# Transformer layer with gated recurrence, sparse and cross attention, retrieved experts

A Trainium2 kernel in raw Bass, and a series of changes to it. Each change is traced through the code, then its result is given.

The layer runs over two blocks of 128 tokens; the sync queue streams weight units through a ring of three buffers, the tensor engine projects them, and the scalar and vector engines evacuate, normalise and mix the results. For each token 128 expert rows are chosen per block, and the pool queue gathers their U and V rows in the order of `ARRIVALS` into six slots, or twelve buffers from `LATE` on. During the second block's trunk the vector engine interleaves dots of the first block's U rows through `turn`; `gelu` and `gate` then turn those dots into weights in `gates[0]`. The first `SOON` V rows are added by the pool queue itself, `LAG` arrivals after their gather, and the remaining ones by the vector and tensor engines afterwards. Counting semaphores such as `dot_done`, `added`, `gated` and `row_landed` order the queues.

## The inputs

The reference program's inputs, by name, type and shape:

~~~text
x: float32 [1, 256, 2048]
mem: float32 [1, 256, 2048]
w_in: float32 [1, 2048, 16784]
lb_logits: float32 [2, 2048]
hg_norm_g: float32 [1, 2048]
kv_norm_g: float32 [1, 256]
ik_norm_g: float32 [1, 128]
ik_norm_b: float32 [1, 128]
w_uk: float32 [1, 16, 256, 128]
w_uv: float32 [1, 16, 256, 128]
rel_bias: float32 [32, 16]
w_branch_a: float32 [1, 2048, 2048]
w_branch_b: float32 [1, 2048, 2048]
w_mix_out: float32 [1, 2048, 2048]
ln1_g: float32 [1, 2048]
ln1_b: float32 [1, 2048]
w_cq: float32 [1, 2048, 2048]
w_ck: float32 [1, 2048, 2048]
w_cv: float32 [1, 2048, 2048]
w_co: float32 [1, 2048, 2048]
ln2_g: float32 [1, 2048]
ln2_b: float32 [1, 2048]
w_pq: float32 [1, 2048, 2048]
peer_keys: float32 [1, 8, 2, 128, 128]
peer_u: float32 [1, 16384, 2048]
peer_v: float32 [1, 16384, 2048]
ln3_g: float32 [1, 2048]
ln3_b: float32 [1, 2048]
~~~

## The kernel

This version passes the check below. Parts that the changes do not touch are left out, as marked.

~~~python
import math
from contextlib import ExitStack
import numpy as np
import concourse.bass as bass
from concourse import mybir
F32 = mybir.dt.float32
U32 = mybir.dt.uint32
ALU = mybir.AluOpType
ACT = mybir.ActivationFunctionType
AX = mybir.AxisListType
P = 128
D = 2048
SEQ = 256
TB = SEQ // P
KT = D // P
UN = 256
UPM = D // UN
DEPTH = 1
ALPHA = (2.0 * DEPTH) ** 0.25
LN_EPS = 1e-5
RMS_EPS = 1e-6
HEADS = 16
PAIRS = HEADS // 2
CHUNK = 64
NCH = SEQ // CHUNK
AT_DH = 128
IDX_DIM = 128
TOPK = min(256, SEQ // 4)
REL_BUCKETS = 32
REL_MAX_DIST = 128
MEM_HEADS = 4
MEM_DH = D // MEM_HEADS
PEER_HEADS = 8
NKEYS = 128
PK = 16
NE = PEER_HEADS * PK
BATCH = 4
BATCHES = NE // BATCH
PIECES = 4
QUADS = HEADS // 4
RING = 3
SLOTS = 6
HALF = 40
FIRST = 52
SOON = 40
GATED = 112
LAG = 4
MASKED = -1e30
TAKEN = -3e38
C_HQ, C_HF, C_HI, C_HG, C_AQ = 0, D, 2 * D, 3 * D, 4 * D
C_CKV = 5 * D
C_IQ = C_CKV + 256
C_IK = C_IQ + D
IK_COLS = IDX_DIM + HEADS
C_GA = C_IK + IK_COLS
C_GB = C_GA + D
U_CKV, U_IK = 0, 1
U_HG = 2
U_CK = U_HG + 4 * PAIRS
U_IQ = U_CK + UPM
U_GA = U_IQ + UPM
U_AQ = U_GA + 2 * UPM
U_WB = U_AQ + 2 * UPM
U_MIX = U_WB + UPM
U_CV = U_MIX + UPM
U_CQ = U_CV + UPM
U_CO = U_CQ + UPM
U_PQ = U_CO + UPM
UNITS = U_PQ + UPM
def units_of(tb):
    return [u for u in range(UNITS) if tb == 0 or not (U_CK <= u < U_IQ or U_CV <= u < U_CQ)]
PLACE = {(tb, u): tb * UNITS + n for tb in range(TB) for n, u in enumerate(units_of(tb))}
LOADS = len(PLACE)
def stored_at(u):
    for first, kinds, end in ((U_HG, 4, U_CK), (U_GA, 2, U_AQ), (U_AQ, 2, U_WB)):
        if first <= u < end:
            j, rest = divmod(u - first, 2 * kinds)
            return first + kinds * (2 * j + rest % 2) + rest // 2
    return u
def steps_in_order():
    order = []
    for tb in range(TB):
        order.append((tb, "S0", 0))
        order += [(tb, name, j) for j in range(QUADS) for name in ("F", "Q", "I", "G")]
        if tb == 0:
            order += [(tb, "CK", j) for j in range(UPM)]
        order += [(tb, "IQ", j) for j in range(4)]
        order += [(tb, name, j) for j in range(4) for name in ("GA", "WA")]
        order += [(tb, name, j) for j in range(4) for name in ("AQ", "GB")]
        order += [(tb, name, j) for name in ("WB", "MIX") for j in range(4)]
        if tb == 0:
            order += [(tb, "CV", j) for j in range(UPM)]
        order += [(tb, name, j) for name in ("CQ", "CO") for j in range(4)]
        order += [(tb, "PQ", 0), (tb, "SC", 0), (tb, "PQ", 1)]
        for k in range(2, PEER_HEADS):
            order += [(tb, "PQ", k), (tb, "SC", k - 1)]
        order.append((tb, "SC", PEER_HEADS - 1))
    return order
STEP = {s: n for n, s in enumerate(steps_in_order())}
def on_vector(s):
    if s < SOON:
        return False
    return s % 2 == 1 if s >= NE + 64 else s % 3 == 2
def summed_to(s):
    return sum(on_vector(n) for n in range(s + 1))
def used_to(s):
    return s + 1 - SOON - summed_to(s)
def arrivals():
    order = []
    for e in range(NE):
        order.append(("U", e))
        if e >= FIRST and len(order) - e <= (e - FIRST + 1) * SOON // (NE - FIRST):
            order.append(("V", len(order) - e - 1))
    late = len(order)
    order += [("V", SOON + n) for n in range(8)]
    done = SOON + 8
    for e in range(NE):
        order.append(("U", NE + e))
        upto = SOON + 8 + 7 * (e + 1) // 5
        order += [("V", s) for s in range(done, upto)]
        done = upto
    order += [("V", s) for s in range(done, TB * NE)]
    return order, late
ARRIVALS, LATE = arrivals()
def row_buffers():
    count = SLOTS + 2 * RING
    held, loads, table = [None] * count, [0] * count, {}
    taken = [-1] * count
    for n, row in enumerate(ARRIVALS):
        b = min(range(SLOTS if n < LATE else count), key=lambda i: taken[i])
        table[row] = (b, loads[b], held[b])
        held[b], taken[b], loads[b] = row, n, loads[b] + 1
    return table
ROWS = row_buffers()
def group(tb):
    return 4 // (tb + 1)
K_ID, K_MEAN, K_AMASK, K_RESET, K_CAUS, K_IOTA = 0, 128, 256, 384, 896, 1280
K_ALPHA = 1296
K_END = 1424
def constants():
    c = np.zeros((P, K_END), np.float32)
    i = np.arange(P)
    c[:, K_ID:K_ID + P] = np.eye(P)
    c[:, K_MEAN:K_MEAN + P] = 1.0 / P
    c[:, K_AMASK:K_AMASK + P] = (i[:, None] <= i[None, :]) & (i[:, None] // CHUNK == i[None, :] // CHUNK)
    c[:, K_RESET:K_RESET + 512] = (np.arange(512) % CHUNK != 0)[None, :]
    c[:, K_CAUS:K_CAUS + 256] = np.where(np.arange(256)[None, :] <= P + i[:, None], 0.0, MASKED)
    c[:, K_CAUS + 256:K_CAUS + 384] = np.where(i[None, :] <= i[:, None], 0.0, MASKED)
    c[:, K_IOTA:K_IOTA + PK] = np.arange(PK)[None, :]
    c[:, K_ALPHA:K_ALPHA + P] = np.eye(P) * ALPHA
    return c
def bucket_hits():
    dist = np.maximum(255 - np.arange(384), 0)
    exact = REL_BUCKETS // 2
    large = exact + (np.log(np.maximum(dist, 1) / exact) / math.log(REL_MAX_DIST / exact) * (REL_BUCKETS - exact)).astype(np.int64)
    bucket = np.where(dist < exact, dist, np.minimum(large, REL_BUCKETS - 1))
    return (bucket[None, :] == np.arange(REL_BUCKETS)[:, None]).astype(np.float32)
class Chain:
    def __init__(self, eng, sem):
        self.eng, self.sem, self.k = eng, sem, 0
    def link(self, ins):
        ins.then_inc(self.sem, 1)
        self.k += 1
        self.eng.wait_ge(self.sem, self.k)
def trunk_layer(nc, x_tok, x_cols, mem_cols, units, const, hits, rel_bias, lb_logits, hg_norm, ln2_cols, kv_g, ik_g, ik_b,
                w_ukv, keys_cols, ln_rows, peer_u, peer_v, rb_scratch, out):
    kc_scratch = nc.dram_tensor("kc_scratch", (P, 4096), F32, kind="Internal").ap()
    vc_scratch = nc.dram_tensor("vc_scratch", (P, 4096), F32, kind="Internal").ap()
    with ExitStack() as ctx:
        def sem(name):
            return ctx.enter_context(nc.semaphore(name))
        SIZE = 53200
        arena = ctx.enter_context(nc.sbuf_tensor("arena", [P, SIZE], F32))
        top = [0]
        def take(n):
            top[0] += n
            assert top[0] <= SIZE, top[0]
            return arena[:, top[0] - n:top[0]]
        def inside(region, at, n):
            return region[:, at:at + n]
        w_ring = take(RING * 4096)
        W = [inside(w_ring, 4096 * s, 4096) for s in range(RING)]
        rows_area = take(SLOTS * D)
        C = take(K_END)
        R_X, R_O, R_M, R_B, H0, H1, acc = (take(D) for _ in range(7))
        S = take(8192)
# ... lines 187 to 192 left out
        stats = take(96)
        gates = [take(NE) for _ in range(TB)]
        experts = [take(NE).bitcast(U32) for _ in range(TB)]
        v16 = take(32)
        i16 = take(32).bitcast(U32)
# ... lines 198 to 202 left out
        idxh = take(2 * PK)
        dots = [take(NE) for _ in range(TB)]
        h_tok = [H0, H1]
        xt = R_X
# ... lines 207 to 255 left out
        PS = ctx.enter_context(nc.psum_tensor("PS", [P, 8, 512], F32))
        PJ = [PS[:, b, :] for b in range(4)]
        B = [PS[:, 4 + b, :] for b in range(4)]
        def bank_of(tb, name, j):
            return PJ[STEP[tb, name, j] % 4]
        def evacuated(tb, name, j):
            return STEP[tb, name, j] + 1
        def computed(tb, u):
            return PLACE[tb, u] + 1
        def groups_before(tb):
            return 4 * tb
        def in_head(tb, g):
            return g * group(tb), (g + 1) * group(tb)
# ... lines 269 to 310 left out
        def _(sp):
            def load_unit(tb, u):
                p = PLACE[tb, u]
                if p >= RING:
                    sp.wait_ge(proj_done, p - RING + 1)
                sp.dma_start(W[p % RING], units[stored_at(u)]).then_inc(w_landed[p % RING], 16)
# ... lines 317 to 325 left out
            def load_low_rank(tb, pair):
                sp.dma_start(wukv[pair % 2], w_ukv[pair]).then_inc(ukv_in[pair % 2], 16)
# ... lines 328 to 341 left out
            for tb in range(TB):
                for u in units_of(tb):
                    if (tb, u) != (0, U_CKV):
                        load_unit(tb, u)
                    if tb == 0 and u == U_IK:
                        sp.dma_start(C, const).then_inc(const_in, 16)
                    if u == U_GA + 6:
# ... lines 349 to 353 left out
                    if u == U_AQ + 2:
                        for g in range(2):
                            load_bias(tb, g)
                    if tb == 0 and u in (U_AQ + 8, U_AQ + 12, U_WB):
                        j = (u - U_AQ) // 4 - 2
                        sp.wait_ge(kv_ps, j + 1)
                        for pair in range(2 * j + 2, 2 * j + 4):
                            load_low_rank(tb, pair)
                        if j < 2:
                            load_bias(tb, j + 2)
                    if tb == 1 and U_AQ + 5 < u < U_WB + 2 and (u - U_AQ) % 4 in (3, 1):
                        pair = (u - U_AQ - 3) // 4 * 2 + (u - U_AQ - 3) % 4 // 2
                        sp.wait_ge(kv_ps, 4 + pair - 1)
                        load_low_rank(tb, pair)
                        load_bias(tb, pair)
                    if tb == 0 and u == U_WB + 2:
                        sp.dma_start(xt.rearrange("p (k t) -> p k t", k=KT), x_block[:, :, P:2 * P]).then_inc(x1_in, 16)
                    if tb == 0 and u == U_MIX + 4:
                        sp.dma_start(row_kv, kv_g.partition_broadcast(P)).then_inc(norm_rows_in[1], 16)
                        sp.dma_start(row_ikg, ik_g.partition_broadcast(P)).then_inc(norm_rows_in[1], 16)
                        sp.dma_start(row_ikb, ik_b.partition_broadcast(P)).then_inc(norm_rows_in[1], 16)
                    if tb == 1 and u == U_MIX + 3:
                        sp.dma_start(ln_g[1], ln_rows[0].partition_broadcast(P)).then_inc(ln_in[1], 16)
                        sp.dma_start(ln_b[1], ln_rows[1].partition_broadcast(P)).then_inc(ln_in[1], 16)
                    if tb == 1 and u == U_MIX + 5:
                        sp.wait_ge(kept_out, 48)
                        for m in range(2):
                            load_kept(m)
                    if tb == 1 and u == U_CQ + 4:
                        sp.wait_ge(h_done, 2)
                        sp.dma_start(ln_g[1], ln_rows[2].partition_broadcast(P)).then_inc(ln_in[1], 16)
                        sp.dma_start(ln_b[1], ln_rows[3].partition_broadcast(P)).then_inc(ln_in[1], 16)
                    if tb == 1 and u in (U_CQ + 6, U_CO):
                        load_kept(2 if u < U_CO else 3)
                    if u == U_PQ + 2:
# ... lines 389 to 400 left out
        def _(pool):
# ... lines 402 to 431 left out
            def gather(kind, s):
                tb, e = divmod(s, NE)
                b, _, before = ROWS[kind, s]
                if kind == "U" and e % PK == 0:
                    pool.wait_ge(chosen, s // PK + 1)
                if before is None:
                    if b >= SLOTS:
                        pool.wait_ge(proj_done, max(p for p in range(LOADS) if p % RING == (b - SLOTS) // 2) + 1)
                elif before[0] == "U":
                    pool.wait_ge(dot_done, before[1] + 1)
                elif before[1] < SOON:
                    pool.wait_ge(added, before[1] + 1)
                elif on_vector(before[1]):
# ... lines 445 to 462 left out
            for n, (kind, s) in enumerate(ARRIVALS):
                gather(kind, s)
                if n >= LAG and ARRIVALS[n - LAG][0] == "V" and ARRIVALS[n - LAG][1] < SOON:
                    add_row(ARRIVALS[n - LAG][1])
        @block.tensor
        def _(pe):
            mm = nc.tensor.matmul
            def unit(tb, u, step, at, rows, act_t, width=P, halves=(0, 1), ks=range(KT), inputs=None, cols=UN):
# ... lines 471 to 473 left out
                for n in [n for n in halves if n < parts]:
                    if n == 0 and ks[0] == 0:
                        if p:
                            pe.wait_ge(w_landed[p % RING], 16 * (p // RING + 1))
                        if at == 0 and s >= 4:
                            pe.wait_ge(evac_done, s - 3)
                    for k in ks if n == halves[0] else range(KT):
                        if inputs and n == 0:
                            inputs(k)
                        if rows:
# ... lines 484 to 490 left out
                        ins = mm(bank[:, first:first + rhs.shape[1]], lhs, rhs, start=k == 0, stop=k == KT - 1)
                    if n == parts - 1 and k == KT - 1:
                        ins.then_inc(proj_done, 1)
            def pair(tb, u, step, rows, act_t, inputs=None):
                unit(tb, u, step, 0, rows, act_t, inputs=inputs)
                unit(tb, u + 1, step, UN, rows, act_t)
            def transpose(dst, src):
                return nc.tensor.transpose(dst, src, ident)
            def first_pieces(k):
                if k % (KT // PIECES) == 0:
                    piece = k // (KT // PIECES)
                    pe.wait_ge(x_in[piece], 16)
                    pe.wait_ge(w_landed[0] if piece == PIECES - 1 else w0_in[piece], 16)
            def second_block(k):
                if k == 0:
                    pe.wait_ge(x1_in, 16)
# ... lines 507 to 538 left out
            def hg_mean(q):
                pe.wait_ge(sq_sb, q + 1)
                mm(B[1], mean_m, a_sq, start=True, stop=True).then_inc(ms_ps, 1)
# ... lines 542 to 601 left out
            def sparse_body(tb, j):
                actions = (keys_values, logits, turn_probs, attend)
                for n in range(8):
                    name, u = ("AQ", U_AQ + 4 * j + n // 2) if n < 4 else ("GB", U_AQ + 4 * j + n // 2)
                    unit(tb, u, (tb, name, j), n // 2 % 2 * UN, False, xt, halves=(n % 2,))
                    if j and tb == 0 and n % 2:
                        actions[n // 2](0, j - 1)
                    elif j and tb == 1:
                        actions[n % 4](1, 2 * (j - 1) + n // 4)
            def turn_h(tb, q):
                pe.wait_ge(h_done, tb + 1)
                for k in range(4):
                    ins = transpose(B[q][:, k * P:(k + 1) * P], h_tok[tb][:, (4 * q + k) * P:(4 * q + k + 1) * P])
                ins.then_inc(tr_ps, 1)
            def turn_scaled(tb, q):
                pe.wait_ge(unit_var, 4 * tb + q + 1)
                for k in range(4):
                    ins = transpose(B[q][:, k * P:(k + 1) * P], h_tok[tb][:, (4 * q + k) * P:(4 * q + k + 1) * P])
                ins.then_inc(ts_ps, 1)
# ... lines 621 to 648 left out
            def queries(tb, k, inputs=None):
                unit(tb, U_PQ + k, (tb, "PQ", k), 0, False, h_t, inputs=inputs)
# ... lines 651 to 733 left out
                def turned(k):
                    if k % 4 == 0:
                        pe.wait_ge(tr_sb, 4 * tb + k // 4 + 1)
# ... lines 737 to 761 left out
                def scaled(k):
                    if k % 4 == 0:
                        q = k // 4
                        pe.wait_ge(tv_sb if q % 2 else ts_sb, 2 * tb + q // 2 + 1)
# ... lines 766 to 773 left out
            trunk(1)
            pe.wait_ge(evac_done, len(STEP))
            first_used = [1, used_to(NE - 1) + 1]
            for s in range(SOON, TB * NE):
                tb, e = divmod(s, NE)
                Y = PJ if tb else B
                if not on_vector(s):
# ... lines 781 to 789 left out
        def _(act):
            chain = Chain(act, act_chain)
            fn = nc.scalar.activation
            def mark(ins, s, value):
                ins.then_inc(s, 1)
                act.wait_ge(s, value)
            def evacuate(tb, name, j, dst, src, how=ACT.Copy, scale=1.0):
                mark(fn(dst, src, how, scale=scale), evac_done, evacuated(tb, name, j))
            def gelu(n):
                cols = dots[0][:, 0:HALF] if n == 0 else dots[0][:, HALF:NE]
                act.wait_ge(dot_done, NE if n else HALF)
                mark(fn(cols, cols, ACT.Gelu), gelu_done, n + 1)
            def norms(tb):
# ... lines 803 to 824 left out
            def decayed_keys(q):
                act.wait_ge(kd_ps, q)
                mark(fn(a_kd, B[0], ACT.Copy), kd_sb, q)
            def squares(q):
                act.wait_ge(ot_ps, q)
                mark(fn(a_sq, B[0], ACT.Square), sq_sb, q)
            def mean_roots(q):
                act.wait_ge(ms_ps, q)
                chain.link(fn(a_sq, B[1], ACT.Ln, bias=eps_rms))
                mark(fn(a_sq, a_sq, ACT.Exp, scale=-0.5), rs_sb, q)
# ... lines 835 to 877 left out
            def relu_out(tb, g):
                g_all = groups_before(tb) + g
                act.wait_ge(sidx_ps, g_all + 1)
                if g >= 2:
                    act.wait_ge(acc_done, g_all - 1)
                mark(fn(relu[g % 2], B[2 + g % 2], ACT.Relu, scale=IDX_DIM ** -0.5), relu_sb, g_all + 1)
            def index_queries(tb, j):
                act.wait_ge(proj_done, computed(tb, U_IQ + 2 * j + 1))
                if j == 0:
                    act.wait_ge(qk_ready, 4 * QUADS * (tb + 1))
                evacuate(tb, "IQ", j, iq[:, j * 512:(j + 1) * 512], bank_of(tb, "IQ", j))
            def keys_out(j):
                act.wait_ge(proj_done, computed(0, U_CK + j))
                evacuate(0, "CK", j, kc_t[:, j * 512:(j + 1) * 512], bank_of(0, "CK", j))
# ... lines 892 to 917 left out
            def attended_out(tb, g):
                lo, hi = in_head(tb, g)
                g_all = groups_before(tb) + g
                act.wait_ge(ob_ps, g_all + 1)
                mark(fn(ob_t[:, lo * P:hi * P], B[0][:, 0:(hi - lo) * P], ACT.Copy), ob_sb, g_all + 1)
            def q_out(tb, j):
                act.wait_ge(proj_done, computed(tb, U_AQ + 4 * j + 1))
                if j >= 2:
                    act.wait_ge(lg_ps, groups_before(tb) + (j - 1) * (tb + 1))
                elif j == 0:
                    act.wait_ge(mixa_done, 4 * (tb + 1))
                evacuate(tb, "AQ", j, aq[j % 2], bank_of(tb, "AQ", j), scale=AT_DH ** -0.5)
            def gate_out(tb, j):
                act.wait_ge(proj_done, computed(tb, U_AQ + 4 * j + 3))
                evacuate(tb, "GB", j, gate_b[:, j * 512:(j + 1) * 512], bank_of(tb, "GB", j), ACT.Sigmoid)
# ... lines 933 to 958 left out
            def rstd(tb):
                act.wait_ge(lnv_done, 2 * tb + 1)
                chain.link(fn(rs, mv[:, 1:2], ACT.Ln, bias=eps_ln))
                mark(fn(rs, rs, ACT.Exp, scale=-0.5), lnr_done, 2 * tb + 1)
            def turned_out(tb, q):
                act.wait_ge(tr_ps, 4 * tb + q + 1)
                mark(fn(h_t[:, q * 512:(q + 1) * 512], B[q], ACT.Copy), tr_sb, 4 * tb + q + 1)
            def cross_exps(tb, m):
                act.wait_ge(cl_rd, 4 * tb + m + 1)
                if m:
                    act.wait_ge(ct_ps, 4 * tb + m)
                mark(fn(pc, B[0][:, 0:256], ACT.Exp, scale=MEM_DH ** -0.5, bias=cneg, accum_out=csum), ce_done, 4 * tb + m + 1)
            def cross_turned(tb, m):
                act.wait_ge(ct_ps, 4 * tb + m + 1)
                if m:
                    act.wait_ge(co_ps, 4 * tb + m)
                mark(fn(ptc, B[1][:, 0:256], ACT.Copy), ct_sb, 4 * tb + m + 1)
            def cross_attended(tb, m):
                act.wait_ge(co_ps, 4 * tb + m + 1)
                mark(fn(oc_t[:, m * 512:(m + 1) * 512], B[2], ACT.Copy), co_sb, 4 * tb + m + 1)
            def cq_out(tb, m):
                act.wait_ge(proj_done, computed(tb, U_CQ + 2 * m + 1))
                if m >= 2:
                    act.wait_ge(cl_ps, 4 * tb + m - 1)
                evacuate(tb, "CQ", m, qc[m % 2], bank_of(tb, "CQ", m))
            def load_root():
                chain.link(fn(warm, eps_ln, ACT.Sqrt))
            def turned_scaled(tb, q):
                act.wait_ge(ts_ps, 4 * tb + q + 1)
                for k in range(4):
                    f = 4 * q + k
                    ins = fn(h_t[:, f * P:(f + 1) * P], B[q][:, k * P:(k + 1) * P], ACT.Identity,
                             scale=ln2_g[:, f:f + 1], bias=ln2_b[:, f:f + 1])
                ins.then_inc(ts_sb, 1)
            def queries_out(tb, k):
                act.wait_ge(proj_done, computed(tb, U_PQ + k))
                if k >= 2:
                    act.wait_ge(tops_rd, PEER_HEADS * tb + k - 1)
                evacuate(tb, "PQ", k, qp[k % 2], bank_of(tb, "PQ", k)[:, 0:256])
            def scores_out(tb, k):
                act.wait_ge(tops_rd, PEER_HEADS * tb + k + 1)
                evacuate(tb, "SC", k, scores[:, k * 256:(k + 1) * 256], bank_of(tb, "SC", k)[:, 0:256])
            def gate_exps(tb):
                act.wait_ge(chosen, PEER_HEADS * (tb + 1))
                mark(fn(gates[tb], gates[tb], ACT.Exp), gexp_done, tb + 1)
            def trunk(tb):
                norms(tb)
                for j in range(QUADS):
                    hg_body(tb, j)
                    if (tb, j) == (1, 1):
                        gate_exps(0)
                q = QUADS * (tb + 1)
                if tb == 0:
                    keys_out(0)
                    decayed_keys(q)
                    keys_out(1)
                    keys_out(2)
                    squares(q)
                    keys_out(3)
                    mean_roots(q)
                    for j in range(4, UPM):
                        keys_out(j)
                    for j in range(4):
                        index_queries(0, j)
                else:
                    index_queries(1, 0)
                    decayed_keys(q)
                    index_queries(1, 1)
                    index_queries(1, 2)
                    squares(q)
                    index_queries(1, 3)
                    mean_roots(q)
                    gelu(0)
                for j in range(4):
                    for n in range(2):
                        s = 2 * j + n
                        act.wait_ge(proj_done, computed(tb, U_GA + 4 * j + 2 * n + 1))
                        if n == 0:
                            if j == 0:
                                act.wait_ge(oh_done, QUADS * (tb + 1))
                            elif j >= 2:
                                act.wait_ge(mixa_done, 4 * tb + j - 1)
                            evacuate(tb, "GA", j, ga[j % 2], bank_of(tb, "GA", j), ACT.Sigmoid)
                        else:
                            if j >= 2:
                                act.wait_ge(mixa_done, 4 * tb + j - 1)
                            evacuate(tb, "WA", j, yb[j % 2], bank_of(tb, "WA", j))
                        if s < 4 * (tb + 1):
                            relu_out(tb, s)
                q_out(tb, 0)
                gate_out(tb, 0)
                for j in range(1, 4):
                    sparse_body(tb, j)
                for g in range(3 * (tb + 1), 4 * (tb + 1)):
                    kv_out(tb, g)
                    exps(tb, g)
                    probs_out(tb, g)
                    attended_out(tb, g)
                for j in range(4):
                    act.wait_ge(proj_done, computed(tb, U_WB + 2 * j + 1))
                    if j >= 2:
                        act.wait_ge(mixb_done, 4 * tb + j - 1)
                    evacuate(tb, "WB", j, yb[j % 2], bank_of(tb, "WB", j))
                for j in range(4):
                    rows_out(tb, "MIX", 0, j)
                rstd(tb)
                if tb == 0:
                    for j in range(UPM):
                        act.wait_ge(proj_done, computed(0, U_CV + j))
                        evacuate(0, "CV", j, vc_t.rearrange("p (b n) -> p b n", b=2)[:, :, j * UN:(j + 1) * UN],
                                 bank_of(0, "CV", j).rearrange("p (b n) -> p b n", b=2))
                        if j >= 4:
                            turned_out(0, j - 4)
                else:
                    for q in range(4):
                        turned_out(1, q)
                for m in range(MEM_HEADS):
                    if m:
                        cross_exps(tb, m - 1)
                        cross_turned(tb, m - 1)
                    cq_out(tb, m)
                    if m:
                        cross_attended(tb, m - 1)
                last = MEM_HEADS - 1
                cross_exps(tb, last)
                cross_turned(tb, last)
                cross_attended(tb, last)
                for j in range(4):
                    rows_out(tb, "CO", 1, j)
                load_root()
                act.wait_ge(lnv_done, 2 * tb + 2)
                mark(fn(rs, mv[:, 1:2], ACT.Sqrt, bias=eps_ln), lnr_done, 2 * tb + 2)
                act.wait_ge(ln2c_in, 16)
                for q in (0, 2):
                    turned_scaled(tb, q)
                queries_out(tb, 0)
                scores_out(tb, 0)
                queries_out(tb, 1)
                for k in range(2, PEER_HEADS):
                    queries_out(tb, k)
                    scores_out(tb, k - 1)
                scores_out(tb, PEER_HEADS - 1)
            trunk(0)
            trunk(1)
            gelu(1)
            def weigh_row(s):
                tb, e = divmod(s, NE)
                gh = gates[tb][:, e:e + 1]
                if tb:
# ... lines 1108 to 1116 left out
            act.wait_ge(gated, 2)
            for s in range(SOON, NE):
                if s == GATED:
                    gate_exps(1)
                weigh_row(s)
            act.wait_ge(weighed, 2)
            for s in range(NE, TB * NE):
                if s == NE + PK:
                    act.wait_ge(var3_done, 1)
                    mark(fn(rs3, mv3[:, 1:2], ACT.Sqrt, bias=eps_ln), root3_done, 1)
# ... lines 1127 to 1131 left out
        def _(dve):
# ... lines 1133 to 1135 left out
            def mark(ins, s, value):
                ins.then_inc(s, 1)
                dve.wait_ge(s, value)
            def dot(s):
                tb, e = divmod(s, NE)
                b, nth, _ = ROWS["U", s]
                dve.wait_ge(row_landed[b], 16 * (nth + 1))
                mark(v.tensor_tensor_reduce(rows[b], rows[b], h_tok[tb], 1.0, 0.0, ALU.mult, ALU.add, dots[tb][:, e:e + 1]),
                     dot_done, s + 1)
            def add_row(s):
                tb, e = divmod(s, NE)
                b, nth, _ = ROWS["V", s]
                if tb:
                    dve.wait_ge(gh_done, e + 1)
                elif summed_to(s) == 1:
                    dve.wait_ge(added, SOON)
                dve.wait_ge(row_landed[b], 16 * (nth + 1))
                mark(v.scalar_tensor_tensor(sums[tb], rows[b], gates[tb][:, e:e + 1], sums[tb], ALU.mult, ALU.add),
                     v_summed, summed_to(s))
            def gate(n):
                cols = slice(HALF, NE) if n else slice(0, HALF)
                dve.wait_ge(gelu_done, n + 1)
                mark(v.tensor_tensor(gates[0][:, cols], gates[0][:, cols], dots[0][:, cols], ALU.mult), gated, n + 1)
            at = [0]
            def turn(n):
                end = min(at[0] + n, NE)
                for e in range(at[0], end):
                    dot(e)
                at[0] = end
# ... lines 1165 to 1222 left out
            def masked_scores(q):
                dve.wait_ge(at_ps, q)
                mask = C[:, K_AMASK:K_AMASK + P].bitcast(U32).unsqueeze(1).to_broadcast([P, 4, P])
                mark(v.copy_predicated(a_at.rearrange("p (g i) -> p g i", g=4), mask,
                                       B[1].rearrange("p (g i) -> p g i", g=4)), at_sb, q)
# ... lines 1228 to 1243 left out
            def gated_sums(q):
                dve.wait_ge(sq_sb, q)
                mark(v.tensor_tensor(a_t2, B[0], a_gr, ALU.mult), t2_done, q)
# ... lines 1247 to 1257 left out
            def hg_body(tb, j):
# ... lines 1259 to 1265 left out
                if tb:
                    turn(2)
                if old:
                    masked_scores(q)
                    next_states(q)
                    gated_sums(q)
                if tb:
                    turn(2)
                if tb and j < 2:
                    choose(0, 4 + 2 * j)
                dve.wait_ge(gate_rd, q + 1)
# ... lines 1277 to 1280 left out
                if tb:
                    turn(2)
                dve.wait_ge(lf_ready, q + 1)
                link(v.tensor_tensor_scan(a_g, C[:, K_RESET:K_RESET + 512], a_f, 0.0, ALU.mult, ALU.add))
# ... lines 1285 to 1295 left out
                if tb:
                    turn(2)
                if tb and j < 2:
                    choose(0, 5 + 2 * j)
                if (tb, j) == (1, 1):
                    weigh(0)
            def accumulate_scores(tb, g):
                n, g_all = group(tb), groups_before(tb) + g
                width = 512 // n
                lo, hi = in_head(tb, g)
                dve.wait_ge(relu_sb, g_all + 1)
                if g == 0:
                    link(v.memset(score, 0.0))
                for h in range(lo, hi):
                    o = (h - lo) * width
                    ins = v.scalar_tensor_tensor(score[:, 0:width], relu[g % 2][:, o:o + width], iw[:, h:h + 1], score[:, 0:width],
                                                 ALU.mult, ALU.add)
                    if h == hi - 1:
                        mark(ins, acc_done, g_all + 1)
                    else:
                        link(ins)
# ... lines 1317 to 1326 left out
            def next_biases(tb, g):
                n, g_all = group(tb), groups_before(tb) + g
                width = 512 // n
                loads = 2 if tb == 0 else 4
                dve.wait_ge(th_in[g % 2], 16 * (2 * tb + g // 2 + 1))
                mark(v.tensor_tensor(biases.rearrange("p (h x) -> p h x", h=n), th[g % 2].rearrange("p (h x) -> p h x", h=n),
                                     sel_mask[:, 0:width].unsqueeze(1).to_broadcast([P, n, width]), ALU.add), bias_rd, g_all + 1)
            def biased(tb, g):
                n, g_all = group(tb), groups_before(tb) + g
                dve.wait_ge(lg_ps, g_all + 1)
                if g:
                    dve.wait_ge(pt_ps, g_all)
                link(v.tensor_tensor(lg, B[2], biases, ALU.add))
                mark(v.tensor_reduce(nmax[:, 0:n], lg.rearrange("p (h x) -> p h x", h=n), AX.X, ALU.max, negate=True),
                     lg_rd, g_all + 1)
# ... lines 1342 to 1347 left out
            def add_residual(tb, name, which, j):
                dve.wait_ge(evac_done, evacuated(tb, name, j))
                cols = h_tok[tb][:, j * 512:(j + 1) * 512]
                link(v.scalar_tensor_tensor(cols, cols, ALPHA, yz[j % 2], ALU.mult, ALU.add))
                mark(v.bn_stats(stats[:, 6 * j:6 * j + 6], cols), z_done, tb * 8 + which * 4 + j + 1)
            def rows_scaled(tb, loads):
                rows = h_tok[tb]
                dve.wait_ge(ln_in[tb], loads)
                link(v.tensor_tensor(rows, rows, ln_g[tb], ALU.mult))
                return v.tensor_tensor(rows, rows, ln_b[tb], ALU.add)
            def first_norm(tb):
                mark(v.bn_aggr(mv, stats[:, 0:24]), lnv_done, 2 * tb + 1)
                dve.wait_ge(lnr_done, 2 * tb + 1)
                link(v.tensor_scalar(h_tok[tb], h_tok[tb], mv[:, 0:1], rs, ALU.subtract, ALU.mult))
                mark(rows_scaled(tb, 32), h_done, tb + 1)
            def second_norm(tb):
                mark(v.bn_aggr(mv, stats[:, 0:24]), lnv_done, 2 * tb + 2)
                dve.wait_ge(lnr_done, 2 * tb + 2)
                link(v.reciprocal(rs, rs))
                for q in range(4):
                    cols = h_tok[tb][:, q * 512:(q + 1) * 512]
                    mark(v.tensor_scalar(cols, cols, mv[:, 0:1], rs, ALU.subtract, ALU.mult), unit_var, 4 * tb + q + 1)
                dve.wait_ge(ln2c_in, 16)
                for q in (1, 3):
                    dve.wait_ge(ts_ps, 4 * tb + q + 1)
                    for k in range(4):
                        f = 4 * q + k
                        ins = v.tensor_scalar(h_t[:, f * P:(f + 1) * P], B[q][:, k * P:(k + 1) * P],
                                              ln2_g[:, f:f + 1], ln2_b[:, f:f + 1], ALU.mult, ALU.add)
                    ins.then_inc(tv_sb, 1)
            def final_rows(tb):
                dve.wait_ge(ts_ps, 4 * tb + 4)
                mark(rows_scaled(tb, 64), h_final, tb + 1)
            def cross_head(tb, m):
                n = 4 * tb + m + 1
                dve.wait_ge(cl_ps, n)
                link(v.reduce_max(cmax, B[0][:, 0:256], AX.X))
                mark(v.tensor_scalar(cneg, cmax, -MEM_DH ** -0.5, None, ALU.mult), cl_rd, n)
                dve.wait_ge(ce_done, n)
                link(v.reciprocal(crec, csum))
                mark(v.tensor_scalar(pc, pc, crec, None, ALU.mult), cp_done, n)
            def trunk(tb):
                norms(tb)
                if tb == 0:
                    dve.wait_ge(const_in, 16)
                for j in range(QUADS):
                    hg_body(tb, j)
                q = QUADS * (tb + 1)
                masked_scores(q)
                next_states(q)
                if tb:
                    turn(3)
                gated_sums(q)
                if tb:
                    turn(3)
                normed_out(q)
                if tb:
                    turn(3)
                for s in range(8):
                    if tb and s == 1:
                        gate(0)
                    if s < 4 * (tb + 1):
                        accumulate_scores(tb, s)
                    if s == 0 and tb:
                        turn(2)
                    if s % 2:
                        j = s // 2
                        dve.wait_ge(evac_done, evacuated(tb, "WA", j))
                        mark(v.tensor_tensor(mix_t[:, j * 512:(j + 1) * 512], ga[j % 2], yb[j % 2], ALU.mult), mixa_done, 4 * tb + j + 1)
                    if s == 4 * (tb + 1) - 1:
                        select(tb)
                    if tb:
                        turn(2)
                groups = 4 * (tb + 1)
                next_biases(tb, 0)
                for g in range(groups):
                    biased(tb, g)
                    normed(tb, g)
                    if g + 1 < groups:
                        next_biases(tb, g + 1)
                    if tb:
                        turn(3)
                for j in range(4):
                    dve.wait_ge(evac_done, evacuated(tb, "WB", j))
                    cols = slice(j * 512, (j + 1) * 512)
                    link(v.tensor_tensor(yb[j % 2], gate_b[:, cols], yb[j % 2], ALU.mult))
                    mark(v.tensor_tensor(mix_t[:, cols], mix_t[:, cols], yb[j % 2], ALU.add), mixb_done, 4 * tb + j + 1)
                    if tb:
                        turn(3)
                dve.wait_ge(xtok_in[tb], 16)
                for j in range(4):
                    add_residual(tb, "MIX", 0, j)
                    if tb and j < 3:
                        turn(3)
                first_norm(tb)
                if tb:
                    turn(4)
                for m in range(MEM_HEADS):
                    cross_head(tb, m)
                    if tb:
                        turn(3)
                for j in range(4):
                    add_residual(tb, "CO", 1, j)
                    if tb and j < 3:
                        turn(3)
                second_norm(tb)
                choose(tb, 0)
                final_rows(tb)
                mark(v.tensor_scalar(sums[tb], h_tok[tb], ALPHA, None, ALU.mult), begun, tb + 1)
            trunk(0)
            for k in range(1, 4):
                choose(0, k)
            trunk(1)
            turn(NE)
            gate(1)
            def last_norm(tb, banks, done):
                parts = [sums[tb][:, c * 512:(c + 1) * 512] for c in range(4)]
                for c in range(4):
                    link(v.tensor_tensor(parts[c], parts[c], banks[c], ALU.add))
                    link(v.bn_stats(stats[:, 48 + 6 * c:54 + 6 * c], parts[c]))
                mark(v.bn_aggr(mv3, stats[:, 48:72]), var3_done, tb + 1)
                dve.wait_ge(fin_in, 32)
                for c in range(4):
                    cols = slice(c * 512, (c + 1) * 512)
                    link(v.scalar_tensor_tensor(done[:, cols], parts[c], mv3[:, 0:1], fin_g[:, cols], ALU.subtract, ALU.mult))
                dve.wait_ge(root3_done, tb + 1)
                link(v.reciprocal(rs3, rs3))
                for c in range(4):
                    cols = slice(c * 512, (c + 1) * 512)
                    mark(v.scalar_tensor_tensor(done[:, cols], done[:, cols], rs3, fin_b[:, cols], ALU.mult, ALU.add),
                         fin_done, 4 * tb + c + 1)
            for kind, s in ARRIVALS[LATE:]:
                if kind == "U":
                    dot(s)
                    k, more = divmod(s - NE, 6)
                    if more == 1 and k < PEER_HEADS - 1:
                        choose(1, k + 1)
                else:
                    if s == GATED + 8:
                        weigh(1)
                    if s == NE + PK:
                        dve.wait_ge(v_used, used_to(NE - 1))
                        last_norm(0, B, acc)
                    if on_vector(s):
                        add_row(s)
            dve.wait_ge(v_used, used_to(TB * NE - 1))
            last_norm(1, PJ, fin_x)
def columns(a):
    return a.reshape(a.shape[0], KT, P).transpose(2, 1, 0).reshape(P, KT * a.shape[0])
def as_units(w):
    n = w.shape[1] // UN
    return w.reshape(KT, P, n, UN).transpose(2, 1, 0, 3).reshape(n, P, KT * UN)
def kernel(**inputs):
# ... lines 1501 to 1505 left out
    def cut(at, j):
        return as_units(w_in[:, at + UN * j:at + UN * (j + 1)])[0]
# ... lines 1508 to 1518 left out
    order += list(w_b) + list(w_mix) + list(w_cv) + list(w_cq) + list(w_co) + list(w_pq)
    assert len(order) == UNITS
    def low_rank(w):
        return w.reshape(PAIRS, 2, 2, P, P).transpose(0, 3, 2, 1, 4).reshape(PAIRS, P, 512)
# ... lines 1523 to 1544 left out
    args = [nc.dram_tensor(n, v.shape, mybir.dt.from_np(v.dtype), kind="ExternalInput").ap() for n, v in arrays.items()]
    rb_scratch = nc.dram_tensor("rb_scratch", (HEADS, P, 384), F32, kind="Internal").ap()
    out = nc.dram_tensor("out", (TB, P, D), F32, kind="ExternalOutput").ap()
# ... lines 1548 to 1551 left out
~~~

## The check

Each version is built for the chip and then run in the instruction-level simulator with its race detector on. The run must end, and the outputs must be finite and agree with the reference within bounds. A version can fail by a data race (a PSUM bank conflict among them), a semaphore race, a deadlock, NaN or inf, wrong values, a read of memory that it has not written, or a refusal by the build. The simulator fills memory that was never written with NaN and refuses most reads of bytes that still belong to an earlier tile.

## Change 1, to the kernel above

~~~diff
--- before.py
+++ after.py
@@ -40,9 +40,9 @@
 QUADS = HEADS // 4
 RING = 3
 SLOTS = 6
-HALF = 40
-FIRST = 52
-SOON = 40
+HALF = 56
+FIRST = 72
+SOON = 44
 GATED = 112
 LAG = 4
 MASKED = -1e30
@@ -109,8 +109,8 @@
     order = []
     for e in range(NE):
         order.append(("U", e))
-        if e >= FIRST and len(order) - e <= (e - FIRST + 1) * SOON // (NE - FIRST):
-            order.append(("V", len(order) - e - 1))
+        if FIRST <= e < FIRST + SOON:
+            order.append(("V", e - FIRST))
     late = len(order)
     order += [("V", SOON + n) for n in range(8)]
     done = SOON + 8
@@ -1028,7 +1028,6 @@
                     squares(q)
                     index_queries(1, 3)
                     mean_roots(q)
-                    gelu(0)
                 for j in range(4):
                     for n in range(2):
                         s = 2 * j + n
@@ -1045,6 +1044,8 @@
                             evacuate(tb, "WA", j, yb[j % 2], bank_of(tb, "WA", j))
                         if s < 4 * (tb + 1):
                             relu_out(tb, s)
+                if tb:
+                    gelu(0)
                 q_out(tb, 0)
                 gate_out(tb, 0)
                 for j in range(1, 4):
@@ -1404,8 +1405,6 @@
                 if tb:
                     turn(3)
                 for s in range(8):
-                    if tb and s == 1:
-                        gate(0)
                     if s < 4 * (tb + 1):
                         accumulate_scores(tb, s)
                     if s == 0 and tb:
@@ -1419,6 +1418,8 @@
                     if tb:
                         turn(2)
                 groups = 4 * (tb + 1)
+                if tb:
+                    gate(0)
                 next_biases(tb, 0)
                 for g in range(groups):
                     biased(tb, g)
@@ -1433,12 +1434,12 @@
                     link(v.tensor_tensor(yb[j % 2], gate_b[:, cols], yb[j % 2], ALU.mult))
                     mark(v.tensor_tensor(mix_t[:, cols], mix_t[:, cols], yb[j % 2], ALU.add), mixb_done, 4 * tb + j + 1)
                     if tb:
-                        turn(3)
+                        turn(4)
                 dve.wait_ge(xtok_in[tb], 16)
                 for j in range(4):
                     add_residual(tb, "MIX", 0, j)
                     if tb and j < 3:
-                        turn(3)
+                        turn(4)
                 first_norm(tb)
                 if tb:
                     turn(4)
~~~

The change sets `HALF` to 56, `FIRST` to 72 and `SOON` to 44, issues one early V row per U row, moves `gelu(0)` and `gate(0)` after their eight-step loops, and lengthens seven `turn` calls. Two things are to be checked: whether `dot_done` can reach `HALF` without vector work that waits behind `gelu(0)`, and whether `ARRIVALS` holds each V row exactly once.

In `trunk(1)` the scalar queue reaches `gelu(0)`, which waits for `dot_done` at 56, after `relu_out` for s = 0 to 7 and the GA and WA evacuations. The vector queue's printed `turn` calls give 4 × 4 × 2 = 32 dots in `hg_body`, 9 after it, 2 extra at s = 0 and 2 per s: 57 when s = 6 ends, 59 after the loop. Its waits on `relu_sb` and `evac_done` for WA are met by scalar work ahead of `gelu(0)`. From the vector loop that scalar work needs at most `mixa_done` 6, from s = 3, and `acc_done` 10, from s = 5. `gate(0)` stands after the loop, so 56 is reached first and no circle forms.

`arrivals()` appends V 0 to 43 after U 72 to 115, so `LATE` is 172. The late part adds V 44 to 51, sets `done` to 52, raises `upto` to 52 + 7 * 128 // 5 = 231 and ends with 231 to 255. Each of the 256 rows appears once, and the early columns 0 to 43 lie below `HALF`. `gate(0)` follows dots of U 0 to U 58, all gathered ahead of V 0, and `add_row(0)` follows gather 77, which reuses the slot of U 71 and waits for `dot_done` 72, behind `gate(0)`.

Verdict: it passes the check.

Result: the version passed the check.

## Change 2, on top of change 1

~~~diff
--- before.py
+++ after.py
@@ -1434,12 +1434,12 @@
                     link(v.tensor_tensor(yb[j % 2], gate_b[:, cols], yb[j % 2], ALU.mult))
                     mark(v.tensor_tensor(mix_t[:, cols], mix_t[:, cols], yb[j % 2], ALU.add), mixb_done, 4 * tb + j + 1)
                     if tb:
-                        turn(4)
+                        turn(3)
                 dve.wait_ge(xtok_in[tb], 16)
                 for j in range(4):
                     add_residual(tb, "MIX", 0, j)
                     if tb and j < 3:
-                        turn(4)
+                        turn(3)
                 first_norm(tb)
                 if tb:
                     turn(4)
~~~

The change returns the `turn` calls after the WB and MIX steps of the second block from four dots to three. Two things are to be checked: whether every U row of the first block still gets its dot before `gate(1)`, and whether the slower advance of `dot_done` leaves no gather or `add_row` waiting on a dot that sits behind its own result.

By the printed `turn` calls 59 dots precede `gate(0)`. Then come 8 × 3 in the group loop (83), 4 × 3 after WB (95), 3 × 3 after MIX (104), 4 after `first_norm` (108), 4 × 3 after `cross_head` (120) and 3 × 3 after CO, where `min(at[0] + n, NE)` stops at 128. `turn(NE)` also stands before `gate(1)`, so all 128 dots are issued ahead of it.

V i is arrival 73 + 2i, and `add_row(0)` follows the gather of arrival 77. That gather reuses the slot of U 71 and waits for `dot_done` 72, which the group loop reaches behind `gate(0)`. The early columns 0 to 43 lie below `HALF` = 56.

From U 75 to U 115 the gather of U e waits for the dot of U e − 3. From V 3 to V 43 the gather of V i waits for `added` i − 2, and `add_row(i - 3)` was issued after the gather of V i − 1. Each slot wait points to an earlier arrival, and a `dot` waits only for its own row, so fewer dots per call close no circle.

Verdict: it passes the check.

Result: the version passed the check.

## Change 3, to the kernel above

~~~diff
--- before.py
+++ after.py
@@ -109,7 +109,7 @@
     order = []
     for e in range(NE):
         order.append(("U", e))
-        if e >= FIRST and len(order) - e <= (e - FIRST + 1) * SOON // (NE - FIRST):
+        if FIRST <= e and (e - FIRST) % 15 < 8 and len(order) < NE + SOON:
             order.append(("V", len(order) - e - 1))
     late = len(order)
     order += [("V", SOON + n) for n in range(8)]
~~~

The change replaces the proportional spacing of early V rows in `arrivals()` by bursts of eight in every fifteen U rows, capped by the length of `order`. Two things are to be checked: whether exactly `SOON` V rows are placed before `LATE`, and whether within a burst each reused slot's `added` wait is met by an `add_row` issued earlier under `LAG`.

The test `(e - FIRST) % 15 < 8` holds for U rows 52–59, 67–74, 82–89, 97–104 and 112–119, which is five bursts of eight. The index `len(order) - e - 1` equals the number of V rows already placed, so these are V 0 to 39. A sixth burst would open at U 127, but there `order` holds 128 + 40 = 168 entries, equal to `NE + SOON`, and the cap refuses it. Exactly 40 V rows precede `LATE` = 168, and the late part starts at V 40.

Before `LATE` the six slots rotate, so arrival n reuses the slot of n − 6. The pool loop issues the `add_row` of arrival n − 6 after gather n − 2, ahead of the `added` wait in gather n. V 0, for example, is arrival 53; its `add_row` follows gather 57, and V 3, arrival 59, waits for `added` 1.

Gather 57 itself waits for the dot of U 51. The vector queue issues `gate(0)` after 45 dots, and `gelu(0)` needs 40, with 41 issued before the eight-step loop. Columns 0 to 39 are therefore gated before the first `add_row`.

Verdict: it passes the check.

Result: the version passed the check.

## Change 4, to the kernel above

~~~diff
--- before.py
+++ after.py
@@ -40,9 +40,9 @@
 QUADS = HEADS // 4
 RING = 3
 SLOTS = 6
-HALF = 40
-FIRST = 52
-SOON = 40
+HALF = 32
+FIRST = 46
+SOON = 44
 GATED = 112
 LAG = 4
 MASKED = -1e30
~~~

The change lowers `HALF` to 32 and `FIRST` to 46 and raises `SOON` to 44, leaving the proportional spacing in `arrivals()` as it is. Two things are to be checked: whether every column of `gates[0]` that the early `add_row` calls read has been through `gate` by then without a circular wait, and whether exactly `SOON` V rows precede `LATE`.

`HALF` = 32 makes `gate(0)` write columns 0 to 31 of `gates[0]` and `gate(1)` columns 32 to 127, while the 44 early `add_row` calls read columns 0 to 43. V 32 is arrival 140, so its `add_row` follows gather 144. `gate(1)` follows all 128 dots of the first block, and the last one needs U 127, arrival 170 on the same pool queue. Column 32 thus cannot be gated before its reader.

V 41 is arrival 166, and its `add_row` is issued after gather 170. `gate(1)` waits for `gelu_done` 2, `gelu(1)` for `dot_done` 128, and that dot for U 127 to land. The chain ends at gather 170, so the pool's read of column 41 and the vector write of columns 32 to 127 are unordered: a data race. The vector queue's wait for `added` at `SOON` comes in its late `add_row`, behind `gate(1)`.

The placement holds: `(e - 45) * 44 // 82` rises by at most one per U row to 44. Rows 32 to 40 also use weights without their GELU factor, but values are compared only after the run.

Verdict: it fails with a data race.

Result: the version failed with a data race.

~~~text
RaceCondition: Single-core race (core 0)
WRITE(arena) without proper synchronization with prior op READ(arena) which is Pool instruction #279, but this WRITE is only synchronized with Pool instructions through #275.
Prior Instruction I-1565 :  PL TensorScalarPtr wait:S[row_landed4]>=448 out=[dt.float32@arena_set+20480:[[53200, 128], [1, 2048]]] in=[dt.float32@arena_set+20480:[[53200, 128], [1, 2048]], dt.float32@arena_set+52201:[[53200, 128], [1, 1]]] op0=AluOpType.mult reverse0=False op1=AluOpType.bypass reverse1=False apply_transpose=False is_tensor_scalar_addr=False is_scalar_tensor_tensor=False is_tensor_tensor_scan=False negate_second_output=False  update:S[scaled_row]++1
[cut]
~~~

## Change 5, to the kernel above

~~~diff
--- before.py
+++ after.py
@@ -40,9 +40,9 @@
 QUADS = HEADS // 4
 RING = 3
 SLOTS = 6
-HALF = 40
-FIRST = 52
-SOON = 40
+HALF = 56
+FIRST = 72
+SOON = 44
 GATED = 112
 LAG = 4
 MASKED = -1e30
~~~

The change raises `HALF` to 56, `FIRST` to 72 and `SOON` to 44, leaving the calls of `turn`, `gelu(0)` and `gate(0)` where they are. Two things are to be checked: whether `arrivals()` still places exactly `SOON` V rows before `LATE`, and whether `dot_done` reaches `HALF` without vector work that needs scalar-engine results issued after `gelu(0)`.

With `FIRST` = 72 and `SOON` = 44, `arrivals()` allows (e − 71) * 44 // 56 V rows by U row e. That bound rises by at most one per U row and reaches 44 at e = 127. V 0 to 43 therefore precede `LATE` = 172, each once, and this place holds.

`gelu(0)` stands in the scalar `trunk(1)` after `mean_roots(q)` and before the GA and WA loop, and it waits for `dot_done` at 56. By the printed `turn` calls the vector queue issues 4 × 4 × 2 = 32 dots in `hg_body` and 3 × 3 after it, which makes 41. Next comes `accumulate_scores(1, 0)`; the `turn(2)` that would carry the count on stands behind it.

With `groups_before(1)` = 4, that call waits for `relu_sb` at 5, and the first block's four groups left it at 4. The fifth increment comes from `relu_out(1, 0)`, which stands inside the GA and WA loop, behind `gelu(0)`. The scalar queue waits at 41 of 56 for dots behind the vector queue's wait. The vector queue waits at 4 of 5 for a result behind the scalar queue's wait. Neither can move.

Verdict: it deadlocks.

Result: the version deadlocked.

~~~text
DeadlockException: Deadlock detected!
simulate(): machine quiescent with 17 timeline(s) still parked — deadlock:
  Core 0: DVE waits for ACT, ACT waits for DVE.
  Core 0: DVE is stuck at I-15690 (Memset, kernel.py:1308): relu_sb (Sem167) is 4 and must be >= 5. ACT I-12899 (Activation, kernel.py:883) would add 1, but comes 5 instructions after I-12892, where ACT is stuck; 7 more instructions would add to it.
  Core 0: ACT is stuck at I-12892 (Activation, kernel.py:801): dot_done (Sem218) is 41 and must be >= 56. DVE I-17604 (ISA, kernel.py:1143) would add 1, but comes 5 instructions after I-15690, where DVE is stuck; 214 more instructions would add to it.
[cut]
~~~

## Change 6, on top of change 3

~~~diff
--- before.py
+++ after.py
@@ -40,9 +40,9 @@
 QUADS = HEADS // 4
 RING = 3
 SLOTS = 6
-HALF = 40
-FIRST = 52
-SOON = 40
+HALF = 32
+FIRST = 46
+SOON = 44
 GATED = 112
 LAG = 4
 MASKED = -1e30
~~~

The change lowers `HALF` to 32 and `FIRST` to 46 and raises `SOON` to 44 under the burst rule of eight V rows in fifteen. Two things are to be checked: whether the cap `len(order) < NE + SOON` leaves each V row exactly once in `ARRIVALS`, and whether every gate column an early `add_row` reads has been through `gate` without a circular wait.

Bursts at U 46–53, 61–68, 76–83, 91–98 and 106–113 place V 0 to 39, and a sixth opens at U 121. The cap compares `len(order)` with 172 while U rows are still to come. After U 124 the length is 168 and V 43 goes in; after U 125 it is 170, so V 44 goes in as arrival 170, ahead of U 126 and U 127. The late part starts with V 44 again, and `row_buffers` overwrites `ROWS["V", 44]` with the unused buffer 6, held by nothing.

Gather 170 therefore takes `b` = 6 and waits for `proj_done` 244, since the last load, p = 243, has `p % RING` 0. That load is the second block's last PQ unit, projected from `h_t`, which needs `turn_scaled(1, 0)` and `unit_var` 5 from `second_norm(1)`. The vector queue holds 126 dots after CO step 1; its next dot needs U 126, arrival 171, behind gather 170, and `second_norm(1)` stands behind that dot. The circle is closed.

Columns 32 to 43 also miss `gate(0)`, but `gate(1)`, which writes them, follows `trunk(1)` and is never reached.

Verdict: it deadlocks.

Result: the version deadlocked.

~~~text
DeadlockException: Deadlock detected!
simulate(): machine quiescent with 40 timeline(s) still parked — deadlock:
  core 0 I-10980: parked on DeviceAcquire { device: Engine { engine: PE, component: WAIT_STAGE }, role: OTHER, parts: DeviceParts { mask: 65535, mode: 0 } }
  core 0 I-10980: parked on SemWait { wait: SyncWait { sync_type: semaphore, id: 189, ant_name: Some("unit_var"), wait_mode: sem_ge_imm, wait_value: Some(5), wait_reg: None }, receive_overhead_ns: 29 }
  core 0 I-10981: parked on DeviceAcquire { device: Engine { engine: PE, component: WAIT_STAGE }, role: OTHER, parts: DeviceParts { mask: 65535, mode: 0 } }
  core 0 I-10982: parked on DeviceAcquire { device: Engine { engine: PE, component: WAIT_STAGE }, role: OTHER, parts: DeviceParts { mask: 65535, mode: 0 } }
[cut]
~~~
